# A change to a kernel

A Trainium2 kernel in raw Bass. Each change is traced through the code before it is run; then its result is given, and at the end why.

## The inputs

From the reference program:

~~~python
D_MODEL = 2048
BATCH = 1
SEQ = 256
DEPTH = 2
N_A = DEPTH // 2
N_B = DEPTH - N_A
A_QK_DIM = 128
A_V_DIM = 2 * A_QK_DIM
A_HEADS = D_MODEL // A_V_DIM
A_WIDTH = A_HEADS * A_V_DIM
B_HEAD_DIM = 128
B_HEADS = D_MODEL // B_HEAD_DIM
B_WIDTH = B_HEADS * B_HEAD_DIM
BLOCK = 128
NEG = -1e30
EPS = 1e-5
DN_ALPHA = (2.0 * DEPTH) ** 0.25
DN_BETA = (8.0 * DEPTH) ** -0.25
DEPTH_2 = 1
GRID_W = 64
CTX_LEN = 256
N_MIXERS = 2
S5_GROUP = 16
S5_GROUPS = D_MODEL // S5_GROUP
S5_STATE = 64
S5_DT_MIN = 0.001
S5_DT_MAX = 0.1
HG_HEADS = 16
HG_DK = D_MODEL // HG_HEADS
HG_DV = D_MODEL // HG_HEADS
HG_CHUNK = 32
MLP_HIDDEN = 4 * D_MODEL
NORM_EPS = 1e-6
_drawn_inputs = setup_inputs
def setup_inputs(seed=0):
    out = dict(first_inputs(seed))
    for name, value in second_inputs(seed + 1).items():
        if name != "x":
            out[name + "_2"] = value
    return out
def setup_inputs(seed=0):
    import zlib
    import numpy as np
    out = dict(_drawn_inputs(seed))
    spreads = {}
    factors = {'b_mod': 5.731,
     'a_lam_q1': 7.892,
     'a_lam_k1': 8.0,
     'a_lam_q2': 8.0,
     'a_lam_k2': 6.597,
     'a_subln_g': 25.873,
     'kv_b_mod': 8.0,
     'ctx_2': 83.456,
     'c_ctx_2': 158.848,
     'norm_mix_pre_2': 3.799,
     'norm_mix_post_2': 4.011,
     'norm_mlp_pre_2': 3.584,
     'norm_mlp_post_2': 4.133,
     's5_a_re_2': 200.0,
     's5_a_im_2': 3.732,
     's5_log_dt_2': 4.764,
     's5_b_re_2': 4.348,
     's5_b_im_2': 4.294,
     's5_c_re_2': 4.315,
     's5_c_im_2': 4.269}
    for name, (base, spread) in spreads.items():
        noise = np.random.default_rng([zlib.crc32(name.encode()), seed]).standard_normal(out[name].shape)
        drawn = base * np.exp(spread * noise) if base else spread * noise
        out[name] = __import__('jax').numpy.asarray(drawn.astype(out[name].dtype))
    for name, factor in factors.items():
        out[name] = (out[name] * factor).astype(out[name].dtype)
    return out
~~~

## The kernel

This version passes the check below. Parts that the changes do not touch are left out, as marked.

~~~python
import math
from contextlib import ExitStack
import concourse.bass as bass
from concourse import mybir
F32 = mybir.dt.float32
F32R = mybir.dt.float32r
ALU = mybir.AluOpType
ACT = mybir.ActivationFunctionType
AX = mybir.AxisListType.X
MUL, ADD, SUB, MAX, MIN = ALU.mult, ALU.add, ALU.subtract, ALU.max, ALU.min
D = 2048
KT = 16
# ... lines 13 to 15 left out
GELU_C = math.sqrt(2.0 / math.pi)
# ... lines 17 to 21 left out
class Turns:
    def __init__(self):
        self.at, self.turn, self.had = {}, {}, {}
    def use(self, key, group, dmas=1):
# ... lines 26 to 29 left out
        self.at[key] = (place, self.had[place])
class Order:
    def __init__(self, sems):
        self.sems, self.n, self.own = sems, {}, None
    def up(self, name):
        self.n[name] = self.n.get(name, 0) + 1
        self.own = (self.sems[name], self.n[name])
        return self.sems[name], 1
MODS = ([("m0s", nt) for nt in range(0, 32, 4)] + [("m2a", nt) for nt in range(0, 32, 4)]
        + [("m0g", nt) for nt in range(32, 48, 4)] + [("m1s", nt) for nt in range(0, 32, 4)]
        + [("kv", nt) for nt in range(0, 32, 4)] + [("m1g", nt) for nt in range(32, 48, 4)]
        + [("m2b", nt) for nt in range(32, 64, 4)] + [("m2d", nt) for nt in range(64, 80, 4)]
        + [("m2c", nt) for nt in range(80, 96, 4)])
MOD_END = {g: max(j for j, (h, _) in enumerate(MODS) if h == g) for g, _ in MODS}
MOD_FIRST = {g: min(j for j, (h, _) in enumerate(MODS) if h == g) for g, _ in MODS}
MOD_GROUPS = sorted(MOD_END, key=MOD_END.get)
MOD_OFF = {"m2": 0, "m2x": 96, "m0": 128, "kv": 176, "m1": 208}
MOD_OF = {"m0s": "m0", "m0g": "m0", "m2a": "m2", "m2b": "m2", "m2d": "m2", "m2c": "m2", "m1s": "m1", "m1g": "m1", "kv": "kv"}
# ... lines 48 to 57 stand in the diff
G_TILES = {1 + 10 * p + s: (16 * (N_PRE + 1 + p) + 2 * s, 16 * (N_PRE + 1 + p) + 2 * s + 2) for p in range(3) for s in range(8)}
GATE_OUT = {9 + 10 * p: N_PRE + 1 + p for p in range(3)}
FRONT = [(kind, 0, p) for kind in ("wout0", "q", "g", "k", "v", "wout1") for p in range(4)]
GLU = [(kind, 0, p) for p in range(4) for kind in ("value", "gate")]
# ... lines 62 to 68 stand in the diff
TURNS_AT = ((0, 1, 2), (3,), (4, 5), (6,), (7,), (), (), ())
OPERAND = {"pre": 0, N_Q: 1, N_K: 2, N_GLU: 3, N_MLP: 4}
# ... lines 71 to 73 left out
def mod_done(group):
    return MOD_GROUPS.index(group) + 1
# ... lines 76 to 199 left out
def build(nc, A, out):
    ctx = ExitStack()
    with ctx:
# ... lines 203 to 211 left out
        S = {n: ctx.enter_context(nc.semaphore(n)) for n in names}
# ... lines 213 to 218 left out
        def filled(*key):
            i, n = bank_t.at[key]
            return FILLED[i], n
        def emptied(*key):
            i, n = bank_t.at[key]
            return EMPTIED[i], n
# ... lines 225 to 229 left out
        sbr = lambda name, n: ctx.enter_context(nc.sbuf_tensor(name, [128, n], F32R))
# ... lines 231 to 239 left out
        st = sb("st", 256)
# ... lines 241 to 243 left out
        sb1 = lambda name, n: first.enter_context(nc.sbuf_tensor(name, [128, n], F32))
        AR = sb1("arena", 28672)
        LT = sb1("LT", 2 * 128 * 17)
        L1, L2 = LT[:, 0:2304], LT[:, 2304:4352]
        MSB = sb1("MSB", 2048)
# ... lines 249 to 255 left out
        second.enter_context(nc.sbuf_tensor("x_turn", [128, 4096], F32))
        AH, AL, AW = (second.enter_context(nc.sbuf_tensor(n_, [128, 4096], F32R)) for n_ in ("att_hi", "att_lo", "att_w_hi"))
# ... lines 258 to 261 left out
        HH, HL, DH, DL = (sbr(n_, 4096) for n_ in ("in_hi", "in_lo", "hid_hi", "hid_lo"))
        WHI = sbr("w_hi", 4096)
# ... lines 264 to 271 left out
        def reg(off, n):
            return AR[:, off:off + n]
# ... lines 274 to 277 left out
        def slot(*key):
            i = ring_t.at[key][0]
# ... lines 280 to 282 left out
        def chunk_lo(*key):
            i = ring_t.at[key][0]
# ... lines 285 to 310 left out
        for g2 in range(2):
            sd_dst = reg(tile * 128, 128)[p0:p0 + 16, :].rearrange("p (m g h) -> p m g h", m=4, g=2)
            row_copies.append((sd_dst[:, :, g2, :], sd_src[g2]))
# ... lines 314 to 320 left out
        MOD_W = {"m0s": A["w_mod"][0], "m0g": A["w_mod"][0], "m1s": A["w_mod"][1], "m1g": A["w_mod"][1],
                 "kv": A["kv_w_mod"], "m2a": A["w_mod_2"][0], "m2b": A["w_mod_2"][0], "m2d": A["w_mod_2"][0], "m2c": A["w_mod_2"][0]}
# ... lines 323 to 329 stand in the diff
            group = MODS[j][0]
# ... lines 331 to 340 left out
        L2v = L2[:, :].rearrange("p (r d t) -> p r d t", r=2, t=8)
# ... lines 342 to 345 left out
        tmpb = MSB[:, :].rearrange("p (d h) -> p d h", h=16)
# ... lines 347 to 349 left out
        ct = MSB[:, 0:1152]
        lamv = MSB[:, 1152:1664]
        bd = BBD[:, :].rearrange("p (d r m) -> p d r m", d=8, r=2)
        win = A["a_w_in"][0]
        GXB = [sm[:, 0:512], reg(R3 + 2560, 512)]
# ... lines 355 to 369 left out
        vrows = [MSB[:, 0:1024], MSB[:, 1024:2048]]
# ... lines 371 to 385 left out
        spread = MSB[:, 1024:2048].rearrange("p (b q h) -> p b q h", b=8, q=8)
# ... lines 387 to 396 left out
        bcA, lnG, lnB = reg(24576, 2048), reg(26624, 2048), MSB[:, :]
        res_tmp = sm[:, 0:512]
        exb = [MSB[:, 0:512], MSB[:, 1024:1536]]
        wk = [L2[:, 512 * i:512 * i + 512] for i in range(3)] + [L1[:, 1536:2048]]
        wk2 = L2[:, 0:1024].rearrange("p (i x) -> p i x", i=4)
        aT_ = MSB[:, 256:1792].rearrange("p (i x) -> p i x", i=6)
# ... lines 403 to 421 left out
        zT = kmaj(4096)
        def toep_at(i):
# ... lines 424 to 429 stand in the diff
            return Hs[:, f, k:64 - k:63 - 2 * k]
# ... lines 431 to 434 left out
            return Y[:, 2 * f + i // 2, :, 4 * g4:4 * g4 + 4, :].rearrange("p q g h -> p g q h")
# ... lines 436 to 442 stand in the diff
        PHk, PLk, x_raw = DLk, HHk, kmaj(R3)
        PW, PG = HL[:, 1152:1152 + 512 * NT], WHI[:, 0:512 * NG]
        yN = y_mlp[:, :].rearrange("p (t n) -> p t n", t=2)
# ... lines 446 to 452 stand in the diff
        row_mix, row_mlp = reg(20480, 2048), N1[:, 0:2048]
# ... lines 454 to 456 left out
            return a[:, 4 * q:4 * q + 4, :]
# ... lines 458 to 464 stand in the diff
        def lo_half(h):
            n, q, s = h // 8, h % 8 // 2, h % 2
            return chunk_lo("step", n, q)[:, 2 * s:2 * s + 2, :]
        def tile_hi(i):
            at, n = (PW, NT) if i < 16 * N_PRE else (PG, NG)
            return at[:, 512 * (i % n):512 * (i % n) + 512]
# ... lines 471 to 480 left out
        part_of = [key for key in ring_t.at if key[0] == "mod" and key[-1] < 3 and key[1] not in DVE_MOD]
        part_no = {key: i + 1 for i, key in enumerate(part_of)}
        def spent(key):
# ... lines 484 to 489 left out
                return half_done(8 * key[1] + 2 * key[2] + 1)
# ... lines 491 to 497 stand in the diff
            held = {}
            def place(*key):
                i = ring_t.at[key][0]
# ... lines 501 to 503 left out
                assert order.pop(0) == key
# ... lines 505 to 510 stand in the diff
                for q in range(4):
# ... lines 512 to 555 left out
            def step(n):
# ... lines 557 to 559 left out
                elif kind == "out":
# ... lines 561 to 563 left out
            for n in range(N_W1):
                step(n)
                if n in MOD_AT_STEP:
                    mod(MOD_AT_STEP[n])
# ... lines 568 to 570 left out
            for t in range(35):
                if t in MOD_AT_B:
                    mod(MOD_AT_B[t])
            for n in range(N_W1, N_GLU):
# ... lines 575 to 626 left out
        def gpsimd_program(g):
            o = Order(S)
            def by_pair(dst, src, name):
                n = dst.shape[1] // 2
                for d_ in range(2):
                    for g2 in range(2):
                        g.dma_start(dst[64 * d_:64 * d_ + 64, n * g2:n * g2 + n],
                                    src[d_, 64 * g2:64 * g2 + 64]).then_inc(S[name], 16)
            def proj_out(pnl):
                buf, name, _ = stage(pnl)
                g.wait_ge(*emptied("proj", pnl // 2, pnl % 2))
# ... lines 638 to 660 left out
            for ch in range(16):
# ... lines 662 to 664 left out
                for g2 in range(2):
                    for r_ in range(2):
                        g.tensor_copy(bd[64 * g2:64 * g2 + 64, :, r_, 16 * g2:16 * g2 + 16],
                                      Bb[64 * g2:64 * g2 + 64, r_, d0:d0 + 8, :]
                                      ).then_inc(*o.up("bd" if g2 and r_ else "pool"))
# ... lines 670 to 686 left out
            g.wait_ge(*emptied("kk", 15))
# ... lines 688 to 704 left out
            for b in range(32):
# ... lines 706 to 709 left out
                g.wait_ge(*emptied("bl", b, 1))
# ... lines 711 to 738 left out
        def scalar_program(a):
            o = Order(S)
            def act(dst, src, f, *to, **kw):
                return a.activation(dst, src, f, **kw).then_inc(*(to or o.up("act")))
# ... lines 743 to 747 left out
            def own():
                a.wait_ge(*o.own)
            def rsqrt(dst, var, tmp, r):
                a.wait_ge(S["var"], r + 1)
                act(tmp, var, ACT.Ln)
                own()
                act(dst, tmp, ACT.Exp, *o.up("rs0"), scale=-0.5)
# ... lines 755 to 774 left out
            def in_hi(dst, src, q):
                copy(quarter(dst, q), quarter(src, q), *o.up("hhi"))
            def w_hi(h):
                if h >= 8 * NS:
                    return
                if h % 2 == 0:
                    a.wait_ge(*landed("step", h // 8, h % 8 // 2))
                if h >= 4:
                    a.wait_ge(*half_done(h - 4))
                a.copy(whi(h), raw_half(h)).then_inc(*o.up("whi"))
# ... lines 785 to 791 left out
            def mlp_squares(p):
                for j in range(2):
                    a.wait_ge(*emptied("step", NS - 4 + p, j))
                    own()
                    act(junk_mlp[:, 0:512], yN[:, j, 512 * p:512 * p + 512], ACT.Square, *o.up("ysq"),
                        accum_out=ssq_g[:, 4 * j + p:4 * j + p + 1])
            def finish(n):
# ... lines 799 to 801 left out
                if kind == "q":
                    for j, b in enumerate(bs_):
# ... lines 804 to 806 left out
                elif kind == "g":
                    for j, b in enumerate(bs_):
                        a.wait_ge(*filled("step", n, j))
                        if p:
                            a.wait_ge(*emptied("step", n - 1, j))
                        act(exb[j], b, ACT.Sigmoid, *o.up("gsil"))
                elif kind == "k":
                    for j, b in enumerate(bs_):
# ... lines 815 to 817 left out
                elif kind == "v":
                    if p == 0:
                        a.wait_ge(S["x_out"], 16)
                    for j, b in enumerate(bs_):
                        a.wait_ge(*filled("step", n, j))
                        copy(vN[1][:, j, cs], b, *empty("step", n, j))
                elif kind == "value":
                    for j, b in enumerate(bs_):
                        a.wait_ge(*filled("step", n, j))
                        if n == N_GLU and j == 0:
                            a.wait_ge(S["hlo"], 4 * OPERAND[N_GLU] + 4)
                        copy(aN[:, j, cs], b, *empty("step", n, j))
                elif kind == "gate":
                    for j, b in enumerate(bs_):
# ... lines 832 to 834 left out
                        act(exs[j], b, ACT.Sigmoid, *empty("step", n, j))
                elif kind == "out" and gr == 0:
                    for j, b in enumerate(bs_):
                        a.wait_ge(*filled("step", n, j))
                        copy(yN[:, j, cs], b, *empty("step", n, j))
                elif kind == "out" and gr == 3 and p:
                    mlp_squares(p - 1)
                elif kind == "in":
                    i = 2 * (4 * gr + p)
                    for j, b in enumerate(bs_):
# ... lines 845 to 856 left out
            act(ctmp, ctmp, ACT.Exp, *o.up("cexp"), scale=-1.0)
            a.wait_ge(S["dt"], 64)
            act(tc[:, 2:4], tc[:, 0:2], ACT.Exp, *o.up("dtexp"))
# ... lines 860 to 866 stand in the diff
            def split_in(which, raw_, acol_, bcol_, n_scol, dst, first=8 * NS):
                for k2 in turned_in(which, raw_, acol_, bcol_, n_scol):
                    if k2 > 1:
                        a.wait_ge(*emptied("xt", which, k2 - 3))
                        own()
                        in_hi(dst, raw_, k2 // 2 - 1)
                        w_hi(first + k2 // 2 - 1)
                a.wait_ge(*emptied("xt", which, 6))
                own()
                in_hi(dst, raw_, 3)
                w_hi(first + 3)
            split_in(0, x_raw, sc1, M("m0", 0), 1, PHk)
            def tile(i):
# ... lines 880 to 883 left out
                elif i >= 16 * N_PRE + NG:
                    a.wait_ge(*tile_done(i - NG))
                elif NT <= i < 16 * N_PRE:
# ... lines 887 to 893 left out
            def project(pnl):
# ... lines 895 to 899 left out
                if which == 3:
                    if pnl > 25:
                        a.wait_ge(*emptied("proj", (pnl - 2) // 2, pnl % 2))
                    act(GXB[pnl % 2], b[:, :], ACT.Sigmoid, *o.up("gsig"))
# ... lines 904 to 922 left out
            def square(q):
                if q > 1:
                    own()
                act(MSB[:, 0:512], HC[:, q, :], ACT.Square, *o.up("sq" if q == 7 else "act"), accum_out=ssu[:, q:q + 1])
# ... lines 927 to 979 left out
            for t in range(21):
# ... lines 981 to 998 left out
                if t >= 17:
                    a.wait_ge(*filled("as", 15))
                    w_hi(t - 17)
                    bcast("m0g", bcA, t - 17)
            rsqrt(st[:, 192:208], ssq_a, st[:, 224:240], 1)
            to_T(0)
            for n in range(N_W1):
                if n == N_Q:
                    rsqrt(st[:, 6:8], st[:, 4:6], st[:, 8:10], 2)
# ... lines 1008 to 1010 left out
                elif n == N_K:
                    a.preload_act_table_set(logs)
                    a.wait_ge(*filled("step", N_K - 1, 1))
# ... lines 1014 to 1019 left out
                if n in MOD_AT_STEP:
                    mod(MOD_AT_STEP[n])
            for t in range(35):
# ... lines 1023 to 1034 left out
                if t in MOD_AT_B:
                    mod(MOD_AT_B[t])
            for h in range(8 * N_W1, 8 * N_W1 + 4):
                w_hi(h)
            to_T(1)
            bcast("m1g", bcA)
            for n in range(N_W1, N_GLU):
                round_of(n, n == N_GLU - 1)
            rsqrt(st[:, 6:8], st[:, 4:6], st[:, 8:10], 3)
            for t2 in range(2):
                a.wait_ge(S["ln"], 3 + t2)
                act(y_mlp_rows, xv[:, t2, :], ACT.Square, *o.up("sq" if t2 else "act"), accum_out=ss_lat[:, t2:t2 + 1])
                own()
            rsqrt(rsu, varu, tmpu, 4)
# ... lines 1049 to 1057 left out
            def z_step(k):
                a.wait_ge(*filled("z", k))
                for g2 in range(2):
                    copy(z_place(k, g2), z_bank(k, g2), *(empty("z", k) if g2 else o.up("act")))
            for f in range(2):
                for i in range(8):
# ... lines 1064 to 1098 stand in the diff
                    bcast("mix", row_mix)
                if n % 2 == 0 and n > N_GLU:
                    squares((n - N_GLU) // 2 - 1)
            a.preload_act_table_set(logs)
            squares(3)
            rsqrt(st[:, 0:2], st[:, 2:4], st[:, 4:6], 5)
            for i, (t2, cs) in enumerate(row_halves):
                a.wait_ge(S["xres"], i + 1)
# ... lines 1107 to 1114 stand in the diff
                round_of(n)
                if n in ROW_AT:
                    bcast("mlp", row_mlp)
            mlp_squares(3)
            rsqrt(st[:, 0:2], st[:, 2:4], st[:, 4:6], 8)
        def vector_program(v):
            o = Order(S)
            def tt(dst, x, y, op, *to):
                return v.tensor_tensor(dst, x, y, op).then_inc(*(to or o.up("dve")))
            def ts(dst, x, s1, s2, o1, o2, *to):
                if s2 is None:
                    return v.tensor_scalar(dst, x, s1, None, o1).then_inc(*(to or o.up("dve")))
                return v.tensor_scalar(dst, x, s1, s2, o1, o2).then_inc(*(to or o.up("dve")))
# ... lines 1128 to 1134 left out
            def empty(*key):
                o.own = emptied(*key)
                return o.own[0], 1
            def own():
                v.wait_ge(*o.own)
            def newton(dst, var, tmp, r, *to):
# ... lines 1141 to 1145 left out
                ts(tmp, tmp, -0.5, 1.5, MUL, ADD)
                own()
                tt(dst, dst, tmp, MUL, *to)
            def turned_in(which, dst, acol_, bcol_):
                for k2 in range(0, 8, 2):
# ... lines 1151 to 1153 left out
                    for j in range(2):
                        k = 2 * k2 + j
                        ts(dst[:, k, :], bank("xt", which, k2)[:, 256 * j:256 * j + 256], acol_[:, k:k + 1], bcol_[:, k:k + 1],
# ... lines 1157 to 1163 left out
            def w_lo(h):
                if h >= 8 * NS:
                    return
                v.wait_ge(S["whi"], h + 1)
                tt(lo_half(h), raw_half(h), whi(h), SUB, *o.up("wlo"))
            def in_lo(dst, hi_, src, q, n):
                v.wait_ge(S["hhi"], 4 * OPERAND[n] + q + 1)
                own()
                tt(quarter(dst, q), quarter(src, q), quarter(hi_, q), SUB, *o.up("hlo"))
            def split_in(which, raw_, acol_, bcol_, hi_, dst, n, first=8 * NS):
                for k2 in turned_in(which, raw_, acol_, bcol_):
                    if k2:
                        v.wait_ge(*emptied("xt", which, k2 - 1))
                        in_lo(dst, hi_, raw_, k2 // 2 - 1, n)
                        w_lo(first + k2 // 2 - 1)
                v.wait_ge(*emptied("xt", which, 7))
                in_lo(dst, hi_, raw_, 3, n)
                w_lo(first + 3)
            def round_of(n, last=False):
                for h in range(8 * n + 4, 8 * n + (8 if last else 12)):
                    if h == 8 * n + 11:
                        finish(n)
                    w_lo(h)
                    if n < 8 and h % 2:
                        scan_ctx(1)
                    if n - n % 2 in DVE_MOD.values():
# ... lines 1190 to 1192 left out
            def by_row(dst, p, row, squared, spread_, js=range(2)):
                cs = slice(512 * p, 512 * p + 512)
                v.wait_ge(*emptied("bc", spread_, 3))
                for j in js:
                    v.wait_ge(S[squared], 2 * p + j + 1)
                    tt(dst[:, j, cs], dst[:, j, cs], row[:, cs], MUL)
            def mod_piece(n, s):
# ... lines 1200 to 1207 stand in the diff
                to = o.up("dtaken" if k % 4 == 3 else "dve")
                if k == 0:
                    ts(mod_acc(j), w_k, c_k, None, MUL, None, *to)
                else:
                    stt(mod_acc(j), w_k, c_k, mod_acc(j), MUL, ADD, *to)
            def finish(n):
# ... lines 1214 to 1216 left out
                if kind in ("wout0", "wout1"):
                    for j, b in enumerate(bs_):
# ... lines 1219 to 1225 left out
                elif kind == "g":
                    for j, b in enumerate(bs_):
                        v.wait_ge(S["gsil"], 2 * p + j + 1)
                        tt(gN[1][:, j, cs], b, exb[j], MUL, *empty("step", n, j))
                elif kind == "gate":
                    for j in range(2):
                        v.wait_ge(*emptied("step", n, j))
# ... lines 1233 to 1236 left out
                elif kind == "out" and gr:
                    for j, b in enumerate(bs_):
                        v.wait_ge(*filled("step", n, j))
                        if gr == 1:
                            v.wait_ge(*emptied("step", n - 8, j))
# ... lines 1242 to 1245 left out
                elif kind == "in":
                    i = 2 * (4 * gr + p)
                    for j in range(2):
                        sq = SQ[:, 512 * j:512 * j + 512]
                        v.wait_ge(*emptied("step", n, j))
# ... lines 1251 to 1257 left out
            def mod_bias(group):
                j = MOD_END[group]
# ... lines 1260 to 1263 left out
                v.wait_ge(S["mod_sum"], j + 1)
# ... lines 1265 to 1270 left out
            def project(pnl):
# ... lines 1272 to 1275 left out
                g2 = GXB[pnl % 2].rearrange("p (t n) -> p t n", t=2)
# ... lines 1277 to 1434 left out
            v.wait_ge(*emptied("st", "b", 7))
# ... lines 1436 to 1495 left out
            v.wait_ge(*emptied("st", "c", 7))
# ... lines 1497 to 1517 left out
            def u_piece(run, pc):
                gs = slice(16 * pc, 16 * pc + 16)
# ... lines 1520 to 1590 left out
            def scan_ctx(n):
                for k in range(now["k"], now["k"] + n):
                    cur, nxt = now["cur"], now["nxt"]
                    if k == 0:
                        v.wait_ge(*emptied("vc", 31))
# ... lines 1596 to 1607 left out
            for t in range(21):
# ... lines 1609 to 1618 left out
                if 0 <= t - 4 < 16:
                    i = t - 4
                    w_ = 128 * (i % 2 + 1)
                    v.wait_ge(*filled("at", i))
                    if i > 2:
                        v.wait_ge(*filled("ao", i - 3))
                    copy(a_av(i)[:, 0:w_], bank("at", i)[:, 0:w_], *empty("at", i))
                if 0 <= t - 1 < 16:
# ... lines 1627 to 1632 left out
                    if i > 3:
                        v.wait_ge(*filled("at", i - 4))
                    if i > 5:
                        v.wait_ge(*emptied("ao", i - 6))
# ... lines 1637 to 1641 left out
                if t >= 17:
                    w_lo(t - 17)
            v.wait_ge(*emptied("ao", 15))
            ts(ssq_a, ssq_a, 1.0 / 256, 1e-5, MUL, ADD, *o.up("var"))
# ... lines 1646 to 1657 left out
            def layer_norm(l):
# ... lines 1659 to 1663 left out
                ts(st[:, 4:6], mv[:, :, 1], 1e-5, None, ADD, None, *o.up("var"))
# ... lines 1665 to 1667 left out
                for t2 in range(2):
                    for op, sc_, row in ((SUB, mv[:, t2, 0:1], lnG), (MUL, st[:, 6 + t2:7 + t2], lnB)):
                        own()
                        for hf in range(2):
                            cs = slice(1024 * hf, 1024 * hf + 1024)
                            stt(xv[:, t2, cs], xv[:, t2, cs], sc_, row[:, cs], op, MUL if op is SUB else ADD,
# ... lines 1674 to 1679 stand in the diff
                if n == N_Q:
                    layer_norm(0)
                    own()
                    ts(sc1, M("m1", 16), 1.0, None, ADD, None, *o.up("scol"))
                    split_in("q", h_raw["q"], sc1, M("m1", 0), AHk, ALk, N_Q, 8 * n)
                    scan_ctx(2)
                elif n == N_K:
                    v.wait_ge(*emptied("xt", "q", 7))
                    v.wait_ge(*filled("step", N_K - 1, 1))
                    own()
                    ts(sc1, M("kv", 16), 1.0, None, ADD, None, *o.up("scol"))
                    split_in("k", h_raw["k"], sc1, M("kv", 0), AHk, ALk, N_K)
# ... lines 1692 to 1696 left out
                    ts(tz, zz, -1.0, None, MUL, None)
                    own()
                    tt(tz, tz, zz, MIN, *o.up("zt"))
                    ts(lf, zz, 0.0, None, MIN, None)
                    v.wait_ge(S["zl"], 1)
                    own()
                    tt(lf, lf, tz, SUB, *o.up("lf"))
# ... lines 1704 to 1710 stand in the diff
            v.wait_ge(*filled("FN"))
            copy(FN, bank("FN")[:, 0:32].rearrange("p (t h) -> p t h", t=2), *empty("FN"))
# ... lines 1713 to 1735 left out
            for h in range(8 * N_W1, 8 * N_W1 + 4):
                w_lo(h)
# ... lines 1738 to 1745 left out
            v.wait_ge(*emptied("bc", "m1g", 3))
            v.wait_ge(S["x_back"], 16)
# ... lines 1748 to 1754 stand in the diff
            u_norm(1)
# ... lines 1756 to 1761 left out
            for f in range(2):
                for k in range(31):
# ... lines 1764 to 1767 left out
                    if k == 0:
                        v.wait_ge(*emptied("vl", f, 7))
                    own()
# ... lines 1771 to 1800 stand in the diff
            for n in range(N_GLU, N_MLP):
                round_of(n)
            def row_factors(dst, row, squared, spread_, r):
# ... lines 1804 to 1807 left out
                ts(st[:, 2:4], st[:, 2:4], 1.0 / D, 1e-6, MUL, ADD, *o.up("var"))
# ... lines 1809 to 1814 left out
            def x_factor(t2):
                newton(st[:, 12 + t2:13 + t2], st[:, 2 + t2:3 + t2], st[:, 4 + t2:5 + t2], 6 + t2)
                own()
                ts(diag[t2], ident[:, :], st[:, 12 + t2:13 + t2], None, MUL, None, *o.up("xn"))
            def x_var(t2):
                v.wait_ge(S["xsq"], 2 * t2 + 2)
                ts(st[:, 2 + t2:3 + t2], ssq_x[:, 2 * t2:2 * t2 + 1], ssq_x[:, 2 * t2 + 1:2 * t2 + 2], 1.0 / D, ADD, MUL)
                own()
                ts(st[:, 2 + t2:3 + t2], st[:, 2 + t2:3 + t2], 1e-6, None, ADD, None, *o.up("var"))
# ... lines 1824 to 1829 left out
            mod_bias("m2d")
# ... lines 1831 to 1833 left out
            x_factor(1)
# ... lines 1835 to 1841 stand in the diff
            row_factors(yN, row_mlp, "ysq", "mlp", 8)
            for i in range(4):
                add_scaled(yN, i)
        def tensor_program(p):
# ... lines 1846 to 1850 left out
            def room(*key):
                i = bank_t.at[key][0]
                if i in said:
                    p.wait_ge(*emptied(*said[i]))
                said[i] = key
# ... lines 1856 to 1862 stand in the diff
                ended = sum(1 for g_ in MOD_GROUPS if MOD_END[g_] < j)
                if j == MOD_FIRST[group] and ended:
                    p.wait_ge(S["mod_bias"], ended)
                c_ = mod_c(j)
                for i in range(4):
                    c0 = 256 + 2 * (nt + i) if group == "m2a" else mod_base(j) + i
                    rows, by = (mod_acc(j), ones) if j in DVE_MOD else (ROWS, sel[:, c_])
# ... lines 1870 to 1876 stand in the diff
                    p.wait_ge(*landed("mod", j, q))
# ... lines 1878 to 1924 left out
            def multiply(n):
                kind, gr, pn = STEPS[n]
                a_hi, a_lo = (AHk, ALk) if n < N_GLU else (DHk, DLk) if kind == "out" else (HHk, HLk)
                for j in range(2):
                    room("step", n, j)
                for r in range(8):
# ... lines 1931 to 1936 left out
                    elif n == 0:
                        p.wait_ge(*emptied("oT", 0, r))
                    elif n == N_W1 and r % 2 == 0:
                        p.wait_ge(*emptied("oT", 1, r + 1))
                    elif n in OPERAND and r % 2 == 0:
                        p.wait_ge(S["hlo"], 4 * OPERAND[n] + r // 2 + 1)
                    w_hi, w_lo = whi(h), lo_half(h)
# ... lines 1944 to 1964 left out
            def pre_tile(i):
# ... lines 1966 to 1972 left out
                w_hi, w_lo = tile_hi(i), tile_lo(i)
# ... lines 1974 to 2042 left out
            def u_turn(run, pc):
                a_, e = pc // 2, pc % 2
                at = slice(32 * a_, 32 * a_ + 32)
# ... lines 2046 to 2089 left out
            for b in range(33):
# ... lines 2091 to 2099 left out
                if b:
                    p.wait_ge(*emptied("bl", b - 1, 1))
# ... lines 2102 to 2108 left out
            for t_ in range(21):
                if 0 <= t_ - 5 < 16:
# ... lines 2111 to 2114 left out
                    p.wait_ge(*emptied("at", i))
# ... lines 2116 to 2120 left out
                if 0 <= t_ - 4 < 16:
                    i = t_ - 4
                    p.wait_ge(S["amix"], i + 1)
                    room("at", i)
                    for s in range(i % 2 + 1):
                        t = tr(bank("at", i)[:, 128 * s:128 * s + 128], wk[i % 4][:, 128 * s:128 * s + 128])
                    t.then_inc(*fill("at", i))
# ... lines 2128 to 2139 left out
            for n in range(N_W1):
# ... lines 2141 to 2145 left out
                elif n == N_K:
                    turn_in("k", xv)
                    p.wait_ge(S["zf"], 32)
                    p.wait_ge(*emptied("xt", "k", 6))
                    p.wait_ge(*emptied("xt", "k", 7))
                    room("zf")
                    for t2 in range(2):
                        for k in range(KT):
                            t = mm(bank("zf")[:, 16 * t2:16 * t2 + 16], h_raw["k"][:, k, 128 * t2:128 * t2 + 128], zw[:, k, :],
# ... lines 2155 to 2160 stand in the diff
            p.wait_ge(S["lf"], 1)
            for s in range(2):
# ... lines 2163 to 2169 left out
            p.wait_ge(*emptied("FN"))
            for t_ in range(35):
                if 0 <= t_ - 3 < 32:
                    i = t_ - 3
                    h, t2 = i // 2, i % 2
                    p.wait_ge(*emptied("ft", i))
# ... lines 2176 to 2187 left out
                if t_ < 32:
# ... lines 2189 to 2191 left out
                    if t_ == 0:
                        p.wait_ge(*emptied("step", N_W1 - 1, 1))
# ... lines 2194 to 2197 left out
                if t_ in MOD_AT_B:
                    mod(MOD_AT_B[t_])
            p.wait_ge(*emptied("fo", 31))
            to_T(1)
# ... lines 2202 to 2211 stand in the diff
                    p.wait_ge(*landed("ms", f, i))
                    v_chunk(("vl", f, i), slot("ms", f, i).rearrange("p (d r m) -> p d r m", d=8, r=2), UL,
                            64 * (i // 4) + 32 * f + 8 * (i % 4))
            for f in range(2):
                p.wait_ge(S["step"], 31 * (f + 1))
                for i in range(4):
                    four = [(i2, g2) for i2 in (i, i + 4) for g2 in range(2)]
# ... lines 2219 to 2228 left out
                    for j in range(4):
                        out_ = [b[32 * n:32 * n + 32, 128 * j:128 * j + 128] for n in range(4)]
                        for d_ in range(2):
                            for r_ in range(2):
                                for n, (i2, g2) in enumerate(four):
                                    h2 = slice(64 * g2, 64 * g2 + 64)
                                    s_ = Hs[h2, f, 32 * d_:32 * d_ + 32, r_, 4 * i2 + j]
                                    mm(out_[n], s_, cl[i2][h2, d_, j, r_, :], d_ == 0 and r_ == 0, False)
                        for n, (i2, g2) in enumerate(four):
                            t = mm(out_[n], UL[:, 32 * f + 4 * i2 + j + 64 * g2, :], wt[i2][:, 2 * (4 * g4 + j) + g2, :], False, True)
                    t.then_inc(*fill("y", f, i))
                for i in (2, 3):
                    p.wait_ge(*emptied("y", f, i))
                for k in range(4 * f, 4 * f + 4):
                    room("z", k)
                    for q in range(4):
                        t = tr(bank("z", k)[:, 128 * q:128 * q + 128], Y[:, k // 2, 4 * (k % 2) + q, :, :].rearrange("p g h -> p (g h)"))
# ... lines 2246 to 2262 stand in the diff
        block = ctx.enter_context(nc.Block())
# ... lines 2264 to 2297 left out
~~~

## The check

Each version is built for the chip and then run in the instruction-level simulator with its race detector on. The run must end, and the outputs must be finite and agree with the reference within bounds. A version can fail by a data race, a semaphore race, a deadlock, NaN or inf, wrong values, a read of memory that it has not written, or a refusal by the build. The simulator fills memory that was never written with NaN and refuses most reads of bytes that still belong to an earlier tile.

## Change 1, to the kernel above

~~~diff
--- before.py
+++ after.py
@@ -48,10 +48,9 @@
 MOD_AT_PRE = {**{pn: 8 + pn for pn in range(8)}, 9: 16, 11: 17}
 MOD_AT_BL = {0: 18, 9: 19, 10: 20, 19: 21, 20: 22}
 MOD_AT_A = {5: 23, 9: 24, 13: 25}
-MOD_AT_STEP = {0: 26, 1: 27, 2: 28, **{n: 26 + n for n in range(4, 17)}}
+MOD_AT_STEP = {0: 26, 1: 27, 2: 28, **{n: 26 + n for n in range(4, 12)}}
 MOD_AT_LN = (29,)
-MOD_AT_B = {2 + 6 * i: 43 + i for i in range(5)}
-SUMMED = ("m0s", "m2b", "m2d", "m2c")
+MOD_AT_B = {2 + 5 * i: 41 + i for i in range(6)}
 N_PRE, NT, NG = 12, 5, 4
 TILES_FIRST, TILES_B, TILE_M2A = 24, 36, 166
 U_TILES = 8
@@ -62,7 +61,9 @@
 MLP = [(kind, g, p) for g in range(4) for kind in ("in", "out") for p in range(4)]
 STEPS = FRONT + GLU + MLP
 N_Q, N_K, N_W1, N_GLU, N_MLP, NS = 4, 12, 20, len(FRONT), len(FRONT) + len(GLU), len(STEPS)
-DVE_MOD = {48 + i: n for i, n in enumerate((24, 26, 28, 30, 40, 42, 44, 46))}
+DVE_MOD = {38: 12, 39: 14, 40: 16, 47: 20, 48: 24, 49: 26, 50: 28, 51: 30, 52: 40, 53: 42, 54: 44, 55: 46}
+DVE_NO = {j: i for i, j in enumerate(DVE_MOD)}
+SUMS_AT = {12: 37, 14: 38, 16: 39, 18: 40, 20: 46, 22: 47, 26: 48, 28: 49, 30: 50, 31: 51, 42: 52, 44: 53, 46: 54, 48: 55}
 DVE_PART = {(n + (c + 1) // 2, 2 - c % 2 * 2): (j, c) for j, n in DVE_MOD.items() for c in range(4)}
 ROW_AT = {N_GLU: "mix", NS - 6: "mlp"}
 TURNED = ("q", "k", "in")
@@ -323,7 +324,8 @@
         MOD_BIAS = {"m0s": ("bm", 0), "m0g": ("bm", 0), "m1s": ("bm", 48), "m1g": ("bm", 48), "kv": ("bkv", 0),
                     "m2a": ("bm2", 0), "m2b": ("bm2", 0), "m2d": ("bm2", 0), "m2c": ("bm2", 0)}
         def mod_acc(j):
-            return MSB[:, 512 * (j % 2):512 * (j % 2) + 512]
+            at = MSB if j > 47 else L2
+            return at[:, 512 * (DVE_NO[j] % 2):512 * (DVE_NO[j] % 2) + 512]
         def mod_base(j):
             return MOD_OFF[MOD_OF[MODS[j][0]]] + MODS[j][1]
         def mod_c(j):
@@ -424,6 +426,8 @@
             return i // 4 + i % 4 // 2 * 2
         def toep_rows(e):
             return reg(16384 + 2048 * e, 2048)
+        def gelu_at(q):
+            return reg(4096 + 1024 * q, 1024), reg((12288 if q < 2 else 8192) + 1024 * q, 1024)
         def halved(y, f):
             return y.rearrange("p (r v d) -> p v r d", r=2, v=2)[:, :, :, 32 * f:32 * f + 32]
         def state(f, k):
@@ -436,7 +440,7 @@
         def z_bank(k, g2):
             return bank("z", k)[:, :].rearrange("p (q v g c) -> p q v g c", q=4, v=2, g=2)[:, :, :, g2, :]
         def z_place(k, g2):
-            t0 = 8 * g2 + 4 * (k // 4) + k // 2 % 2
+            t0 = 8 * (k // 4) + 4 * g2 + k // 2 % 2
             return zT.rearrange("p k (c q) -> p k q c", q=8)[:, t0:t0 + 3:2, 4 * (k % 2):4 * (k % 2) + 4, :].rearrange("p v q c -> p q v c")
         by_k = lambda a: a[:, :].rearrange("p (k n) -> p k n", k=16)
         HHk, HLk, DHk, DLk, raw, AHk, ALk = (by_k(a) for a in (HH, HL, DH, DL, N1, AH, AL))
@@ -446,7 +450,7 @@
         aN = N1[:, :].rearrange("p (t n) -> p t n", t=2)
         SQ = sm[:, 0:1024]
         exs = [sm[:, 1024 + 512 * j_:1536 + 512 * j_] for j_ in range(2)]
-        ones = st[:, 250:251]
+        ones = st[:, 126:127]
         ssq_g, ssq_x = st[:, 128:136], st[:, 8:12]
         diag = [sm[:, 1024 + 128 * t2:1152 + 128 * t2] for t2 in range(2)]
         pcol, pcol2 = st[:, 64:80], st[:, 80:96]
@@ -458,7 +462,8 @@
         def step_banks(n):
             return [bank("step", n, b)[:, :] for b in range(2)]
         def whi(h):
-            return (AW if h < 8 * N_GLU else WHI)[:, 1024 * (h % 4):1024 * (h % 4) + 1024].rearrange("p (k n) -> p k n", k=2)
+            at = AW if h < 8 * N_GLU else DL if h < 8 * N_GLU + 4 else WHI
+            return at[:, 1024 * (h % 4):1024 * (h % 4) + 1024].rearrange("p (k n) -> p k n", k=2)
         def raw_half(h):
             n, q, s = h // 8, h % 8 // 2, h % 2
             return chunk("step", n, q)[:, 2 * s:2 * s + 2, :]
@@ -491,7 +496,7 @@
             if kind == "proj":
                 return tile_done(16 * key[1] + 4 * key[2] + 3)
             if key[1] in DVE_MOD:
-                return S["dtaken"], 4 * list(DVE_MOD).index(key[1]) + key[2] + 1
+                return S["dtaken"], 4 * DVE_NO[key[1]] + key[2] + 1
             return (S["taken"], part_no[key]) if key[-1] < 3 else filled(*key[:-1])
         def sync_program(sp):
             order = list(ring_t.at)
@@ -505,6 +510,8 @@
                 return slot(*key), LANDED[i]
             def load(key, W, k0, n0, q):
                 dst, sem = place(*key, q)
+                if key[0] == "step" and N_GLU <= key[1] < N_MLP:
+                    q = (0, 2, 1, 3)[q]
                 src = W[k0 + 512 * q:k0 + 512 * q + 512, n0:n0 + 512].rearrange("(k p) n -> p k n", p=128)
                 sp.dma_start(dst.rearrange("p (k n) -> p k n", k=4), src).then_inc(sem, 16)
             def load_w(key, W, k0, n0):
@@ -860,7 +867,7 @@
             def mod(j):
                 a.wait_ge(*filled("mod", j))
                 if j:
-                    a.wait_ge(S["mod_sum"], j)
+                    a.wait_ge(S["mod_sum"], max(i for i in range(j) if i not in DVE_MOD) + 1)
                 copy(ROWS[:, :], bank("mod", j)[:, :], *empty("mod", j))
             for j in range(8):
                 mod(j)
@@ -1064,35 +1071,45 @@
                     v_step(f, i)
             for i in range(4):
                 y_step(0, i)
+            def gelu_square(q):
+                z, e_ = gelu_at(q)
+                own()
+                act(e_, z, ACT.Square, *o.up("gq"))
+            def gelu_sigmoid(q):
+                e_ = gelu_at(q)[1]
+                a.wait_ge(S["gx"], q + 1)
+                act(e_, e_, ACT.Sigmoid, *o.up("gs"), scale=2.0 * GELU_C)
+            def gelu_hi(q):
+                a.wait_ge(S["gz"], q + 1)
+                in_hi(HHk, zT, q)
             for k in range(4):
                 z_step(k)
+            for q in range(2):
+                gelu_square(q)
+            for q in range(2):
+                gelu_sigmoid(q)
+            for q in range(2):
+                gelu_hi(q)
             for i in range(0, 4, 2):
                 y_step(1, i)
+            a.wait_ge(S["step"], 62)
+            for h in range(8 * N_GLU, 8 * N_GLU + 4):
+                w_hi(h)
             for k in range(5, 8, 2):
                 z_step(k)
+            a.wait_ge(*emptied("z", 4))
+            a.wait_ge(*emptied("z", 6))
+            for q in range(2, 4):
+                gelu_square(q)
+            for q in range(2, 4):
+                gelu_sigmoid(q)
+                gelu_hi(q)
             def squares(p):
                 for j in range(2):
                     a.wait_ge(S["gated"], 2 * p + j + 1)
                     own()
                     act(SQ[:, 0:512], aN[:, j, 512 * p:512 * p + 512], ACT.Square, *o.up("gsq"),
                         accum_out=ssq_g[:, 4 * j + p:4 * j + p + 1])
-            a.wait_ge(*filled("z", 7))
-            a.wait_ge(S["step"], 62)
-            for h in range(8 * N_GLU, 8 * N_GLU + 4):
-                w_hi(h)
-            for t in range(6):
-                if 0 <= t - 2 < 4:
-                    q = t - 2
-                    e_ = reg(8192 + 1024 * q, 1024)
-                    a.wait_ge(S["gx"], q + 1)
-                    act(e_, e_, ACT.Sigmoid, *o.up("gs"), scale=2.0 * GELU_C)
-                    a.wait_ge(S["gz"], q + 1)
-                    in_hi(HHk, zT, q)
-                if t < 4:
-                    if t == 0:
-                        a.wait_ge(*emptied("z", 6))
-                    own()
-                    act(reg(8192 + 1024 * t, 1024), reg(4096 + 1024 * t, 1024), ACT.Square, *o.up("gq"))
             for n in range(N_GLU, N_MLP):
                 round_of(n)
                 if n in ROW_AT:
@@ -1107,8 +1124,8 @@
                 own()
                 act(junk_mix[:, cs], xv[:, t2, cs], ACT.Square, *o.up("xsq"), accum_out=ssq_x[:, i:i + 1])
                 if i == 2:
-                    rsqrt(st[:, 12:13], st[:, 2:3], st[:, 4:5], 6)
-            rsqrt(st[:, 13:14], st[:, 3:4], st[:, 5:6], 7)
+                    rsqrt(st[:, 0:1], st[:, 2:3], st[:, 4:5], 6)
+            rsqrt(st[:, 1:2], st[:, 3:4], st[:, 5:6], 7)
             a.wait_ge(S["xn"], 2)
             split_in("mlp", raw, pcol, M("m2", 48), 4, HHk)
             for n in range(N_MLP, NS):
@@ -1200,8 +1217,8 @@
                 j = next(j_ for j_, n_ in DVE_MOD.items() if n_ == n - n % 2)
                 k = 8 * (n % 2) + s
                 c_k, w_k = cwide[:, k, mod_c(j)], chunk("mod", j, k // 4)[:, k % 4, :]
-                if k == 0 and j - 2 in DVE_MOD:
-                    v.wait_ge(S["mod_sum"], j - 1)
+                if k == 0 and DVE_NO[j] > 1:
+                    v.wait_ge(S["mod_sum"], list(DVE_MOD)[DVE_NO[j] - 2] + 1)
                 if k % 4 == 0:
                     v.wait_ge(*landed("mod", j, k // 4))
                 own()
@@ -1674,6 +1691,7 @@
                                 *o.up("ln" if hf and op is MUL else "dve"))
             v.wait_ge(S["x1"], 16)
             v.wait_ge(*emptied("bc", "m0g", 3))
+            v.memset(ones, 1.0).then_inc(*o.up("ones"))
             for n in range(N_W1):
                 if n == N_Q - 1:
                     mod_bias("m1s")
@@ -1704,7 +1722,7 @@
                 round_of(n, n in (N_Q - 1, N_W1 - 1))
                 if n == N_K - 2:
                     mod_bias("kv")
-                elif n == N_K + 2:
+                elif n == N_K + 4:
                     mod_bias("m1g")
             v.wait_ge(*filled("nFT"))
             ts(nFT[0:16, :], bank("nFT")[0:16, 0:256], -1.0, None, MUL, None, *empty("nFT"))
@@ -1748,7 +1766,7 @@
             for n in range(N_W1, N_GLU):
                 round_of(n, n == N_GLU - 1)
             layer_norm(1)
-            v.memset(ones, 1.0).then_inc(*o.up("ones"))
+            v.wait_ge(S["mod_sum"], 48)
             v.wait_ge(S["sq"], 2)
             for t2 in range(2):
                 ts(ss_rows[:, t2, :], of_row, ss_lat[:, t2:t2 + 1], None, MUL, None, *o.up("ss_rows"))
@@ -1771,30 +1789,38 @@
                     tt(halved(t_1, f), halved(t_1, f), vk, ADD)
                     own()
                     tt(state(f, k + 1), halved(t_1, f), halved(t_2, f), ADD, *o.up("step"))
+            def gelu_cube(q):
+                z, e_ = gelu_at(q)
+                v.wait_ge(S["gq"], q + 1)
+                ts(e_, e_, 0.044715, 1.0, MUL, ADD)
+                own()
+                tt(e_, e_, z, MUL, *o.up("gx"))
+            def gelu_gate(q):
+                z, e_ = gelu_at(q)
+                v.wait_ge(S["gs"], q + 1)
+                own()
+                tt(z, z, e_, MUL, *o.up("gz"))
+            for q in range(2):
+                gelu_cube(q)
+            for q in range(2):
+                gelu_gate(q)
             for i in range(1, 4, 2):
                 v.wait_ge(*filled("y", 1, i))
                 copy(y_place(1, i), y_bank(1, i), *empty("y", 1, i))
+                if i == 1:
+                    for q in range(2):
+                        in_lo(HLk, HHk, zT, q, N_GLU)
+            for h in range(8 * N_GLU, 8 * N_GLU + 4):
+                w_lo(h)
             for k in range(4, 8, 2):
                 v.wait_ge(*filled("z", k))
                 for g2 in range(2):
                     copy(z_place(k, g2), z_bank(k, g2), *(empty("z", k) if g2 else o.up("dve")))
-            v.wait_ge(*filled("z", 7))
-            for h in range(8 * N_GLU, 8 * N_GLU + 4):
-                w_lo(h)
-            for t in range(6):
-                if 0 <= t - 2 < 4:
-                    q = t - 2
-                    z, e_ = reg(4096 + 1024 * q, 1024), reg(8192 + 1024 * q, 1024)
-                    v.wait_ge(S["gs"], q + 1)
-                    own()
-                    tt(z, z, e_, MUL, *o.up("gz"))
-                    in_lo(HLk, HHk, zT, q, N_GLU)
-                if t < 4:
-                    z, e_ = reg(4096 + 1024 * t, 1024), reg(8192 + 1024 * t, 1024)
-                    v.wait_ge(S["gq"], t + 1)
-                    ts(e_, e_, 0.044715, 1.0, MUL, ADD)
-                    own()
-                    tt(e_, e_, z, MUL, *o.up("gx"))
+            for q in range(2, 4):
+                gelu_cube(q)
+            for q in range(2, 4):
+                gelu_gate(q)
+                in_lo(HLk, HHk, zT, q, N_GLU)
             mod_bias("m2b")
             own()
             tt(pcol, M("m2", 32), C("npost"), MUL, *o.up("pcol"))
@@ -1835,7 +1861,7 @@
             split_in("mlp", raw, pcol, M("m2", 48), HHk, HLk, N_MLP)
             for n in range(N_MLP, NS):
                 round_of(n)
-                if n == max(DVE_MOD.values()) + 3:
+                if n == max(SUMS_AT) + 1:
                     mod_bias("m2c")
                     own()
                     tt(pcol2, M("m2", 80), C("mpost"), MUL, *o.up("pcol"))
@@ -1856,7 +1882,7 @@
             def sums(j):
                 group, nt = MODS[j]
                 if j in DVE_MOD:
-                    p.wait_ge(S["dtaken"], 4 * list(DVE_MOD).index(j) + 4)
+                    p.wait_ge(S["dtaken"], 4 * DVE_NO[j] + 4)
                     p.wait_ge(S["ones"], 1)
                 else:
                     p.wait_ge(*emptied("mod", j))
@@ -1870,7 +1896,7 @@
                     t = mm(MB0[:, c0:c0 + c_.stop - c_.start], rows[:, 128 * i:128 * i + 128], by, True, True)
                 t.then_inc(S["mod_sum"], 1)
             def mod(j):
-                if j and j - 1 not in [MOD_END[g_] for g_ in SUMMED]:
+                if j and j - 1 != MOD_END["m0s"] and j - 1 not in SUMS_AT.values():
                     sums(j - 1)
                 for q in range(4):
                     w = chunk("mod", j, q)
@@ -2155,6 +2181,8 @@
                                    k == 0, k == KT - 1)
                     t.then_inc(*fill("zf"))
                 multiply(n)
+                if n in SUMS_AT:
+                    sums(SUMS_AT[n])
                 if n in MOD_AT_STEP:
                     mod(MOD_AT_STEP[n])
             room("nFT")
@@ -2202,10 +2230,11 @@
             bcast("m1g", M("m1", 32))
             for n in range(N_W1, N_GLU):
                 multiply(n)
+                if n in SUMS_AT:
+                    sums(SUMS_AT[n])
             u_sums(1)
             for pc in range(8):
                 u_turn(1, pc)
-            sums(MOD_END["m2b"])
             p.wait_ge(S["u_made"], 16)
             for f in range(2):
                 for i in range(8):
@@ -2246,17 +2275,16 @@
                     t.then_inc(*fill("z", k))
             for n in range(N_GLU, N_MLP):
                 multiply(n)
-                if n - 2 in DVE_MOD.values():
-                    sums(48 + (n - 2 - N_GLU) // 2)
+                if n in SUMS_AT:
+                    sums(SUMS_AT[n])
                 if n in ROW_AT:
                     p.wait_ge(S["pcol"], 1)
                     bcast("mix", pcol)
-            sums(MOD_END["m2d"])
             turn_scaled()
             for n in range(N_MLP, NS):
                 multiply(n)
-                if n > N_MLP + 2 and n - 2 in DVE_MOD.values():
-                    sums(next(j for j, n_ in DVE_MOD.items() if n_ == n - 2))
+                if n in SUMS_AT:
+                    sums(SUMS_AT[n])
                 if n in ROW_AT:
                     p.wait_ge(S["pcol"], 2)
                     bcast("mlp", pcol2)
~~~

### Trace

1. Hunks, in order:
- The tables move mods 38, 39, 40 and 47 into `DVE_MOD`, and add `DVE_NO` and `SUMS_AT`.
- `mod_acc` uses L2 for j ≤ 47.
- `gelu_at` sets new scratch places in the arena, and `z_place` changes its tile order.
- `ones` goes from st column 250 to 126. `whi` puts halves 192..195 in `DL`.
- `spent` uses `DVE_NO`. `load` permutes quarters for GLU steps.
- Scalar `mod` waits for the last non-DVE sum. The scalar GELU is split into two halves.
- The scalar `rsqrt` rounds 6 and 7 get destinations `st[:, 0:1]` and `st[:, 1:2]`.
- `mod_piece` has a new wait. The `ones` memset moves earlier. `m1g` bias moves to n = 16. A `mod_sum` 48 wait appears after `layer_norm(1)`.
- The vector GELU is split. `m2c` bias is timed by `max(SUMS_AT) + 1`.
- The tensor program takes its sums from `SUMS_AT`.

2. Is every mod made and summed once? The group ends are 7, 15, 19, 27, 35, 39, 47, 51, 55. Tensor mods are 26, 27, 28, 29, then 30..37 at n = 4..11, and 41..46 at t = 2, 7, .., 27. DVE has 38, 39, 40 and 47..55. `mod(37)` sums 36, then n = 12 sums 37, 14 sums 38, 16 sums 39, 18 sums 40. `mod(41)` skips 40, `mod(42)` sums 41, .., `mod(46)` sums 45. Then 46 comes at n = 20, 47 at 22, 51 at 31, 55 at 48. The order is ascending without a gap, so `mod_sum` counts match indices.

3. Can the bias waits cycle? `sums(36)` at n = 11 needs five biases, and `kv` is fifth, after vector round 10, needing sum 35 from `mod(36)` at n = 10. `sums(40)` at n = 18 needs six. `m1g` runs after vector round 16 and waits for `mod_sum` 40, which `sums(39)` gives after `multiply(16)`. That sum needs `dtaken` 8, which rounds 14 and 15 produce. No cycle appears.

4. Do accumulators collide? 38 has slot 0, 39 slot 1, 40 slot 0, 47 slot 1. Piece 0 of 40 waits for `mod_sum` 39, and of 47 for 40. 48 (MSB slot 0) waits for 41, 49 (slot 1) for 48, 50 for 49. The vector engine's B phase follows `v.wait_ge(*filled("nFT"))`, and the tensor program issues nFT after `sums(40)`. The Trainium skill states that matmuls complete in program order, so L2 is released before `wk2` is reused there. The new `mod_sum` 48 wait covers the later reuse. Other L2 users in rounds 12 to 18 are left out.

5. Scalar `mod(41)` now waits for `mod_sum` `max(..37) + 1` = 38. ROWS was last read by `sums(37)`, and that is its 38th increment. It is the correct value.

6. Is z still paired with its weights? For k < 4, g2 = 0 gives tiles {0,2} and {1,3}, and g2 = 1 gives {4,6} and {5,7}. For k ≥ 4, the tiles are 8..15. Old tiles 4..7 and 8..11 have swapped, hence quarters (0, 2, 1, 3). `load` uses `q = (0, 2, 1, 3)[q]` after `place`, for n = 24..31. Both operands are permuted alike and the contraction is unchanged.

7. GELU handshakes, first half: scalar squares 0 and 1 raise `gq`. Vector cubes raise `gx` after the second scan, scalar sigmoids raise `gs`, gates raise `gz`, `gelu_hi` raises `hhi` 13 and 14, and `in_lo` follows `filled("y", 1, 1)`. Second half: both squares come before cubes 2 and 3, then sigmoid 2, gate 2, hi 2, `in_lo` 2, sigmoid 3. Each wait has an earlier producer. Scalar waits for `emptied("z", 4)` and 6 before reading quarters written by the vector engine. Scratch 12288..14335 avoids zT at 4096..8191; whether other live data sits there is left out.

8. `DL` for halves 192..195: `w_hi` waits for `half_done(188..191)` and `step` 62. Half 196 goes to `WHI` slot 0 during `round_of(24)`, after the z copies. What `DL`, HH and HL hold during the scan is left out.

9. `ones`: the memset precedes round 0, and `sums(38)` waits for `S["ones"]` 1. The printed columns 0..13, 64..95, 128..135, 192..207 and 224..239 do not include 126. Some other columns are left out.

10. The scalar norm hunk: the old line was `rsqrt(st[:, 12:13], st[:, 2:3], st[:, 4:5], 6)`, and the new destination is `st[:, 0:1]`. `rsqrt` ends with `act(dst, tmp, ACT.Exp, *o.up("rs0"), scale=-0.5)`, so the first estimate for t2 = 0 lands in column 0, and for t2 = 1 in column 1. Does the reader follow? The vector program still has `newton(st[:, 12 + t2:13 + t2], st[:, 2 + t2:3 + t2], st[:, 4 + t2:5 + t2], 6 + t2)`, and no hunk touches it. Newton's last line is `tt(dst, dst, tmp, MUL, *to)`, so it multiplies what column 12 or 13 already holds. The scalar writes that supplied those columns are gone.

11. Following that value: `ts(diag[t2], ident[:, :], st[:, 12 + t2:13 + t2], ...)` builds the diagonal for `turn_scaled`, which gives the normalised MLP input. With a stale seed s, one step gives s(1.5 − 0.5·var·s²), which is not 1/sqrt(var) unless s was near it. The MLP input is scaled wrongly per row. The later `ysq` normalisation cannot undo this, because a shift lies between: `split_in` adds `M("m2", 48)`.

12. Is column 0 itself raced? Its scalar write follows `xres` 3, after both t2 = 0 halves, and column 1's follows `xres` 4. The row factors there are spent, so no race shows. Whether columns 12 and 13 were written earlier in the kernel is left out. If never written, the seed is NaN; if used as scratch by earlier stages, it is finite and wrong.

13. Weighing: the rescheduled sums, z permutation and GELU handshakes hold on the printed lines. The certain fault, on every schedule, is the split between `rsqrt` into columns 0 and 1 and `newton` on columns 12 and 13. `st` is a general scratch tensor reused in many phases, so a finite leftover seed is likelier than an unwritten one. The forecast is wrong values, with a never-written or NaN read as the lesser alternative.

Verdict before the run: it gives wrong values (chance of passing: 5 in 100).

### Result

The version read memory that it had not written, or went out of bounds.

~~~text
RuntimeError: Attempt to read data for sbuf tensor st (id: 13) accessed memory that's uninitialized
~~~

## Trying a fix

Step 10 found it, with steps 11 and 12 giving the outcome: the uninitialized tensor st is read in column 12 by newton, round 6, while the scalar estimate now lands in column 0. Restoring both scalar destinations to columns 12 and 13 matches newton and diag.

~~~diff
--- before.py
+++ after.py
@@ -1125,6 +1125,6 @@
                 act(junk_mix[:, cs], xv[:, t2, cs], ACT.Square, *o.up("xsq"), accum_out=ssq_x[:, i:i + 1])
                 if i == 2:
-                    rsqrt(st[:, 0:1], st[:, 2:3], st[:, 4:5], 6)
-            rsqrt(st[:, 1:2], st[:, 3:4], st[:, 5:6], 7)
+                    rsqrt(st[:, 12:13], st[:, 2:3], st[:, 4:5], 6)
+            rsqrt(st[:, 13:14], st[:, 3:4], st[:, 5:6], 7)
             a.wait_ge(S["xn"], 2)
             split_in("mlp", raw, pcol, M("m2", 48), 4, HHk)
~~~

Rounds 6 and 7 again write the columns that newton refines and diag reads, as in the version that passed. No semaphore count or space changes. The remaining risk is a second fault hidden behind the first: the message names no column, and the new place of ones, the L2 accumulators and the GELU scratch rest partly on left-out lines. A pass is likely. Chance of passing: 88 in 100.

The patched version passed the check.

The pass confirms that the two scalar destinations were the whole detected fault (the patched version was not run on a chip). It cures the fault and adds no ordering. It gives up only the move to columns 0 and 1. Moving `newton` and `diag` there instead would need the row factors' last reads ordered before the scalar writes; the printed lines do not show whether they are. "read in column 12 by newton" is inferred: the message gives `st` without a column.

## Why change 1 failed

A version can fail by a read of never-written memory; that rule comes from the stated check. `newton` closes with `tt(dst, dst, tmp, MUL, *to)`, which reads `dst`, so another instruction has to put the estimate there first. Before the change the scalar engine's `rsqrt` did, on the same columns. On a chip, by the code, leftover bytes would seed the refinement and `diag` would scale the MLP input by a wrong factor (not run).

The trace in hindsight. Steps 10 and 11 found the right mismatch. Step 13 chose the wrong outcome: "`st` is a general scratch tensor reused in many phases, so a finite leftover seed is likelier than an unwritten one." General reuse was assumed to include columns 12 and 13.

The printed slices point the other way. `ssq_x` is `st[:, 8:12]` and stops just short. The printed `rsqrt` calls of rounds 2, 3 and 5 and the `row_factors` and `x_var` lines stay in columns 0 to 11, and round 1 uses 192:208 and 224:240. `pcol` starts at 64. Apart from the removed scalar writes, the printed code names columns 12 and 13 only in `x_factor`. A pair that loses its only printed writer points to an unwritten read, though left-out lines could name it too; the run's message settles it.

Step 11 went straight to a finite stale value, although step 12 named the unwritten case as NaN. The simulator refuses such a read before a value matters.

Step 12 also says "The row factors there are spent" without quoting a line that orders their last read before the scalar write to column 0. That claim stays open; the patched version drops that write.

The recounted sums and waits of steps 2 to 5 hold.

To carry over. When a change moves the destination of a first estimate that another engine refines in place, check that the refinement names the same columns. If it does not, list every printed slice covering the old columns to tell a stale value from an unwritten one.
